# A change to a kernel

A Trainium2 kernel in Tile for eight cores. Each change is traced through the code before it is run; then its result is given, and at the end why.

## The inputs

From the reference program:

~~~python
D_MODEL = 1024
BATCH = 1
SEQ = 1024
DEPTH = 2
CHUNK = 64
HEAD_DIM = 64
A_Q_HEADS = 6
A_KV_HEADS = 2
A_GROUP = A_Q_HEADS // A_KV_HEADS
WINDOW = 128
A_PREV_CHUNKS = WINDOW // CHUNK - 1
A_BAND = (A_PREV_CHUNKS + 1) * CHUNK
B_HEADS = 6
B_QK_DIM = 32
B_V_DIM = 2 * B_QK_DIM
Q_BLOCK = 128
POOL_WINDOWS = (2, 4, 8, 16)
C_GROUPS = len(POOL_WINDOWS)
C_GROUP_DIM = 64
A_WIDTH = A_Q_HEADS * HEAD_DIM
B_WIDTH = B_HEADS * B_V_DIM
C_WIDTH = C_GROUPS * C_GROUP_DIM
MIX_WIDTH = A_WIDTH + B_WIDTH + C_WIDTH
IN_SPLITS = (A_Q_HEADS * HEAD_DIM, A_KV_HEADS * HEAD_DIM, A_KV_HEADS * HEAD_DIM,
             B_HEADS * 2 * B_QK_DIM, B_HEADS * 2 * B_QK_DIM, B_WIDTH, C_WIDTH)
IN_WIDTH = sum(IN_SPLITS)
IN_OFFSETS = tuple(int(v) for v in np.cumsum(IN_SPLITS)[:-1])
N_REL_BUCKETS = 32
REL_MAX_DISTANCE = 128
N_ATTN_HEADS = A_Q_HEADS + B_HEADS
D_FF = 2816
CONV_WIDTH = 3
LN_EPS = 1e-5
SUBLN_EPS = 1e-5
NEG_INF = -1e30
ALPHA = (2 * DEPTH) ** 0.25
def setup_float32(seed: int = 0) -> dict:
    key = jax.random.key(0)
    ks = jax.random.split(key, 24)
    f32 = jnp.float32
    nrm = lambda k, shape, sc: jax.random.normal(k, shape, f32) * sc
    return {
        'x': nrm(ks[0], (BATCH, SEQ, D_MODEL), 1.0),
        'w_in': nrm(ks[1], (DEPTH, D_MODEL, IN_WIDTH), D_MODEL ** -0.5),
        'a_sink': nrm(ks[2], (DEPTH, A_Q_HEADS), 0.5),
        'lam_q1': nrm(ks[3], (DEPTH, B_QK_DIM), 0.1),
        'lam_k1': nrm(ks[4], (DEPTH, B_QK_DIM), 0.1),
        'lam_q2': nrm(ks[5], (DEPTH, B_QK_DIM), 0.1),
        'lam_k2': nrm(ks[6], (DEPTH, B_QK_DIM), 0.1),
        'b_subln_g': 1.0 + nrm(ks[7], (DEPTH, B_V_DIM), 0.02),
        'c_pool_w': nrm(ks[8], (DEPTH, C_GROUPS, C_GROUP_DIM, C_GROUP_DIM), C_GROUP_DIM ** -0.5),
        'c_scale': 1.0 + nrm(ks[9], (DEPTH, C_WIDTH), 0.1),
        'w_o': nrm(ks[10], (DEPTH, MIX_WIDTH, D_MODEL), BETA * MIX_WIDTH ** -0.5),
        'ln1_g': 1.0 + nrm(ks[11], (DEPTH, D_MODEL), 0.02),
        'ln1_b': nrm(ks[12], (DEPTH, D_MODEL), 0.02),
        'w_up': nrm(ks[13], (DEPTH, D_MODEL, 2 * D_FF), D_MODEL ** -0.5),
        'conv_w': nrm(ks[14], (DEPTH, CONV_WIDTH, 2 * D_FF), CONV_WIDTH ** -0.5),
        'conv_b': nrm(ks[15], (DEPTH, 2 * D_FF), 0.02),
        'w_down': nrm(ks[16], (DEPTH, D_FF, D_MODEL), BETA * D_FF ** -0.5),
        'ln2_g': 1.0 + nrm(ks[17], (DEPTH, D_MODEL), 0.02),
        'ln2_b': nrm(ks[18], (DEPTH, D_MODEL), 0.02),
        'rel_bias': nrm(ks[19], (N_REL_BUCKETS, N_ATTN_HEADS), 0.5),
    }
def setup_float32(seed=0):
    import zlib
    import numpy as np
    out = dict(_drawn_inputs(seed))
    spreads = {}
    factors = {'a_sink': 8.0,
     'lam_q1': 8.0,
     'lam_k1': 3.223,
     'lam_q2': 3.785,
     'lam_k2': 3.257,
     'b_subln_g': 8.0,
     'conv_b': 6.463}
    for name, (base, spread) in spreads.items():
        noise = np.random.default_rng([zlib.crc32(name.encode()), seed]).standard_normal(out[name].shape)
        drawn = base * np.exp(spread * noise) if base else spread * noise
        out[name] = jnp.asarray(drawn.astype(out[name].dtype))
    for name, factor in factors.items():
        out[name] = (out[name] * factor).astype(out[name].dtype)
    return out
def setup_inputs():
    return {k: jnp.asarray(v).astype(jnp.bfloat16) for k, v in setup_float32(0).items()}
~~~

## The kernel

This version passes the check below. Parts that the changes do not touch are left out, as marked.

~~~python
import math
from contextlib import ExitStack
import numpy as np
import concourse.bass as bass
from concourse import mybir
from concourse.kernels.custom_comms.operand import DstId, remote_transfer
from concourse.libnrt import PhysicalAddress, get_dma_mask_from_physical, logical_to_physical_core_id
BF = mybir.dt.bfloat16
F32 = mybir.dt.float32
AF = mybir.ActivationFunctionType
ALU = mybir.AluOpType
AX = mybir.AxisListType
NP_BF = mybir.dt.np(BF) if hasattr(mybir.dt, "np") else None
ENG = {mybir.EngineType.PE, mybir.EngineType.Activation, mybir.EngineType.DVE, mybir.EngineType.Pool,
       mybir.EngineType.SP}
GROUP = [list(range(8))]
NEG = -1e30
ALPHA = 4.0 ** 0.25
FT = [(0, 128), (128, 128), (256, 96)]
def input_shard_spec():
    c = ("core_a", "core_b", "hbm")
    return {"w_down": (None, c, None)}
def _bucket(rel):
    n = np.abs(rel)
    large = 8 + (np.log(np.maximum(n, 1).astype(np.float32) / np.float32(8))
                 / np.float32(math.log(16)) * np.float32(8)).astype(np.int32)
    large = np.minimum(large, 15)
    return np.where(rel > 0, 16, 0) + np.where(n < 8, n, large)
# ... lines 29 to 34 left out
    two = np.concatenate([np.eye(64), np.eye(64)], 0)
# ... lines 36 to 51 left out
def kernel(tc, ins, outs):
# ... lines 53 to 60 left out
    with (
# ... lines 62 to 67 left out
        tc.tile_pool(name="dram", bufs=1, space=bass.MemoryType.DRAM) as dp,
        tc.manual_schedule(engines=ENG),
    ):
        def bank(b, nb=1, dt=F32):
            n = 512 * nb * (1 if dt == F32 else 2)
            return pp.tile([128, n], dt, name=f"b{b}", tag=f"b{b}_{nb}_{dt}", offset=2048 * b)
        class Coll:
            def __init__(self, outs_, sems):
                self.st, self.outs, self.got = ExitStack(), outs_, set()
                self.cc = self.st.enter_context(tc.collective(replica_groups=GROUP, shared_outs=outs_, sems=sems))
            def send(self, i, src, **kw):
                self.cc.remote_dma_broadcast_einops(self.outs[i], src, remote_sem=self.cc.sems[i], **kw)
            def acquire(self, i):
                self.got.add(i)
                self.cc.wait_inc(self.cc.sems[i], 16, acquire=[self.outs[i]])
            def close(self):
                for i in range(len(self.outs)):
                    if i not in self.got:
                        self.acquire(i)
                self.st.close()
        def open_kv():
            halall = ap.tile([128, 8, 320], BF, name="halall")
            kvall = ap.tile([128, 2, 8, 384], BF, name="kvall", tag="xa")
            return halall, kvall, Coll([halall[:], kvall[:, 0], kvall[:, 1]], 3)
        kvs = open_kv()
        rb = cp.tile([32, 12], BF, name="rb")
        nc.scalar.dma_start(out=rb[:], in_=ins["rel_bias"][:, :])
        ids = cp.tile([128, 704], BF, name="ids")
        nc.scalar.dma_start(out=ids[:], in_=d_id[:, :])
        oh = ids[0:32, 256:640]
        two = ids[:, 640:704]
        ident, anti = ids[:, 0:128], ids[0:64, 128:256]
        x_sb = ap.tile([128, 1024], BF, name="x_sb", tag="mixT")
        WG = ((384, 640), (1792, 2048), (1024, 1408), (1408, 1792), (0, 384), (640, 1024))
        def load_win(l, groups=WG, w=None):
            if w is None:
                w = wp.tile([128, 8, 2048], BF, name="w_in", tag="w_in")
            src = ins["w_in"][l].rearrange("(k p) n -> p k n", p=128)
            for a, b in groups:
                nc.sync.dma_start(out=w[:, :, a:b], in_=src[:, :, a:b])
            return w
# ... lines 109 to 112 left out
        flag = cp.tile([128, 3], F32, name="flag")
        sq_ = nc.gpsimd
        rb15 = cp.tile([128, 12], BF, name="rb15")
        warmj = cp.tile([128, 512], BF, name="junk")
# ... lines 117 to 119 left out
        misc = cp.tile([128, 256], F32, name="misc")
        sink = cp.tile([128, 2, 6], BF, name="sink")
        nc.sync.dma_start(out=sink[:], in_=ins["a_sink"][:, :].unsqueeze(0).to_broadcast([128, 2, 6]))
        lams = cp.tile([128, 4, 2, 32], BF, name="lams")
        rows = cp.tile([70, 128], BF, name="rows")
        cvr = cp.tile([8, 704], BF, name="cvr")
        wbd = cp.tile([128, 2, 2, 128], BF, name="wbd")
        nc.vector.memset(wbd[:].rearrange("p a b c -> p (a b c)").bitcast(F32), 0.0)
        def load_lams():
            nc.gpsimd.dma_start(out=misc[:], in_=d_misc[bass.ds(notfirst, 1), :, :].rearrange("o p f -> p (o f)"))
        def load_lam():
            for i, n in enumerate(("lam_q1", "lam_k1", "lam_q2", "lam_k2")):
                nc.sync.dma_start(out=lams[:, i], in_=ins[n][:, :].unsqueeze(0).to_broadcast([128, 2, 32]))
        def load_rows():
            for i in range(2):
                nc.sync.dma_start(out=wbd[64 * i:64 * i + 64, :, :, 64 * i:64 * i + 64].rearrange("p l t d -> p (l t) d"),
                              in_=ins["c_pool_w"][:, :, :, :].rearrange("l (t g) c d -> g c (l t) d", g=2)[i])
            nc.sync.dma_start(out=rows[64:68, :], in_=ins["c_scale"][:, :].rearrange("l (k p) -> (l k) p", p=128))
            nc.sync.dma_start(out=rows[68:70, 0:64], in_=ins["b_subln_g"][:, :])
            nc.sync.dma_start(out=rows[68:70, 64:128], in_=ins["b_subln_g"][:, :])
            for i, n in enumerate(("ln1_g", "ln1_b", "ln2_g", "ln2_b")):
                nc.sync.dma_start(out=rows[16 * i:16 * i + 16, :], in_=ins[n][:, :].rearrange("l (k p) -> (l k) p", p=128))
        gB = cp.tile([128, 1024], BF, name="gB")
        bB = cp.tile([128, 1024], BF, name="bB")
        def load_late():
            for gu in range(2):
                off = pid * 352 + 2816 * gu
                nc.sync.dma_start(out=cvr[0:6, 352 * gu:352 * gu + 352],
                                  in_=ins["conv_w"][:, :, :].rearrange("l i n -> (l i) n")[:, bass.ds(off, 352)])
                nc.sync.dma_start(out=cvr[6:8, 352 * gu:352 * gu + 352], in_=ins["conv_b"][:, bass.ds(off, 352)])
            nc.sync.dma_start(out=gB[:], in_=ins["ln2_g"][1:2, :].to_broadcast([128, 1024]))
            nc.sync.dma_start(out=bB[:], in_=ins["ln2_b"][1:2, :].to_broadcast([128, 1024]))
        def gate(dst, after):
            nc.gpsimd.tensor_copy(dst, after)
        def load_wo(l, after):
            wo = wp.tile([128, 8, 1024], BF, name="w_o", tag="w_o")
            gate(wo[:, 0, 0:1], after)
            nc.sync.dma_start(out=wo[:], in_=ins["w_o"][l].rearrange("(k p) n -> p k n", p=128))
            return wo
        def load_wu(l):
            wu = wp.tile([128, 8, 704], BF, name="w_up", tag="w_up")
            src = ins["w_up"][l].rearrange("(k p) n -> p k n", p=128)
            for gu in range(2):
                nc.sync.dma_start(out=wu[:, :, 352 * gu:352 * gu + 352],
                                  in_=src[:, :, bass.ds(pid * 352 + 2816 * gu, 352)])
            return wu
        def load_wd(l, after):
            wd = wp.tile([128, 3, 1024], BF, name="w_dn", tag="w_dn")
            gate(wd[:, 0, 0:1], after)
            nc.sync.dma_start(out=wd[:, 0:2, :], in_=ins["w_down"][l, 0:256, :].rearrange("(k p) n -> p k n", p=128))
            nc.sync.dma_start(out=wd[0:96, 2, :], in_=ins["w_down"][l, 256:352, :])
            return wd
        w_o, w_u, w_d = {}, {}, {}
        mhalf = cp.tile([128, 8], F32, name="mhalf")
        nc.vector.memset(mhalf[:], -0.5)
        junk = warmj
        mone = cp.tile([128, 2], F32, name="mone")
        nc.vector.memset(mone[:], -1.0)
        tiny = cp.tile([128, 2], F32, name="tiny")
        nc.vector.memset(tiny[:], 0.0)
        qbp = cp.tile([128, 6, 2, 2, 64], BF, name="qbp")
        nc.vector.memset(qbp[:].rearrange("p a b c d -> p (a b c d)").bitcast(F32), 0.0)
        akx = cp.tile([128, 2, 2, 384], BF, name="akx")
        nc.vector.memset(akx[:].rearrange("p a b c -> p (a b c)").bitcast(F32), 0.0)
        lamc = cp.tile([128, 2], F32, name="lamc")
        nc.vector.memset(lamc[:], 1.0)
        def warm(n, b=7):
            p = bank(b)
            for _ in range(n):
                nc.tensor.matmul(p[:], junk[:, 0:128], junk[:], start=True, stop=True)
        def table(f):
            nc.scalar.activation(tiny[:, 1:2], tiny[:, 0:1], f)
        def transpose_in(src, evac, b0):
            for j in range(4):
                p = bank(b0[j], 1, BF)
                for k in (2 * j, 2 * j + 1):
                    nc.tensor.transpose(p[:, (k - 2 * j) * 128:(k - 2 * j + 1) * 128], src[k // 4][:, k % 4 * 128:(k % 4 + 1) * 128], ident)
                evac(p, j)
        table(AF.Exp)
        warm(5)
        xT = ap.tile([128, 8, 128], BF, name="xT", tag="xT", bufs=2)
        def ev0(p, j):
            dst = xT[:, 2 * j:2 * j + 2, :].rearrange("p k s -> p (k s)")
            (nc.scalar.copy if j % 2 else nc.vector.tensor_copy)(dst, p[:, 0:256])
        transpose_in((x_sb[:, 0:512], x_sb[:, 512:1024]), ev0, (0, 1, 2, 3))
        p = bank(6)
        nc.tensor.matmul(p[0:12, 0:384], rb[:], oh, start=True, stop=True)
        lsb = cp.tile([12, 384], BF, name="lsb")
        nc.vector.tensor_copy(lsb[:], p[0:12, 0:384])
        ldr = dp.tile([12, 384], BF, name="ldr")
        nc.sync.dma_start(out=ldr[:], in_=lsb[:])
        load_win(0, WG[3:4], w_in[0])
        near = ap.tile([64, 12, 192], BF, name="near", tag="actT")
        lap = ldr[:]
        def load_near(h0):
            nc.sync.dma_start(out=near[:, h0:h0 + 6], in_=bass.AP(lap.tensor, lap.offset + 64 + h0 * 384, [[1, 64], [384, 6], [1, 192]]))
        load_near(0)
        load_near(6)
        warm(4)
        biasA = cp.tile([128, 6, 132], BF, name="biasA")
        biasB = cp.tile([128, 6, 1024], BF, name="biasB")
        tmpl = ap.tile([128, 2048], BF, name="tmpl", tag="xb")
        neg2 = float(np.array([NEG, NEG], dtype=c_id.dtype).view(np.float32)[0])
        nc.gpsimd.memset(tmpl[:, 0:1024].bitcast(F32), 0.0)
        nc.gpsimd.memset(tmpl[:, 1024:1472].bitcast(F32), neg2)
        rbf = cp.tile([128, 6], F32, name="rbf")
        nc.vector.tensor_copy(rbf[:], rb15[:, 6:12])
        def bias_far():
            for h in range(6):
                nc.vector.tensor_scalar_add(biasB[:, h, :], tmpl[:, bass.ds((7 - pid) * 64, 1024)], rbf[:, h:h + 1])
        def near_mm(g, h):
            p = bank((4, 5, 7)[g])
            nc.tensor.matmul(p[:, 0:384], anti, near[:, h:h + 2, :], start=True, stop=True)
            return p[:, 0:384].rearrange("p (a b) -> p a b", a=2)
        def bias_a():
            for g in range(3):
                p, hh = near_mm(g, 2 * g), slice(2 * g, 2 * g + 2)
                nc.vector.tensor_copy(biasA[64:128, hh, 0:128], p[64:128, :, 64:192])
                nc.vector.tensor_copy(biasA[0:64, hh, 0:64], p[0:64, :, 128:192])
                nc.vector.tensor_scalar_add(biasA[0:64, hh, 64:128], p[0:64, :, 64:128], flag[0:64, 2:3])
        def bias_b():
            for g in range(3):
                p = near_mm(g, 6 + 2 * g)
                nc.vector.tensor_copy(biasB[:, 2 * g:2 * g + 2, bass.ds(pid * 64 + 384, 192)], p)
        vec = cp.tile([128, 70], F32, name="vec")
        lam_init = [0.8 - 0.6 * math.exp(-0.3 * l) for l in range(2)]
        def vec_params():
            p = bank(7, 1, BF)
            nc.tensor.transpose(p[:, 0:70], rows[:, :], ident[0:70, 0:70])
            nc.vector.tensor_copy(vec[:], p[:, 0:70])
            nc.vector.tensor_scalar_mul(vec[:, 64:68], vec[:, 64:68], 1.0 / ALPHA)
            for l in range(2):
                nc.vector.tensor_scalar_mul(vec[:, 68 + l:69 + l], vec[:, 68 + l:69 + l],
                                            8.0 * (1.0 - lam_init[l]) / ALPHA)
        cv = cp.tile([128, 2, 3, 8], F32, name="cv")
        def conv_params():
            p = bank(6, 1, BF)
            for gu in range(2):
                for t, (o, n) in enumerate(FT):
                    i = gu * 3 + t
                    nc.tensor.transpose(p[0:n, i * 8:i * 8 + 8], cvr[:, 352 * gu + o:352 * gu + o + n], ident[0:8, 0:8])
            pv = p[:, 0:48].rearrange("p (g t c) -> p g t c", g=2, t=3)
            nc.vector.tensor_copy(cv[:, :, 0:2, :], pv[:, :, 0:2, :])
            nc.vector.tensor_copy(cv[0:96, :, 2, :], pv[0:96, :, 2, :])
        lt = cp.tile([128, 2, 2, 32], F32, name="lt")
        ls = cp.tile([128, 2, 2], F32, name="ls")
        neglam = cp.tile([128, 2], F32, name="neglam")
        def lam_params():
            for i in range(2):
                nc.vector.tensor_tensor(out=lt[:, i], in0=lams[:, 2 * i], in1=lams[:, 2 * i + 1], op=ALU.mult)
            nc.vector.tensor_reduce(out=ls[:], in_=lt[:], axis=AX.X, op=ALU.add)
            nc.scalar.activation(ls[:], ls[:], AF.Exp)
            nc.gpsimd.tensor_tensor(out=neglam[:], in0=ls[:, 1], in1=ls[:, 0], op=ALU.subtract)
            for l in range(2):
                nc.gpsimd.tensor_scalar_add(lamc[64:128, l:l + 1], neglam[64:128, l:l + 1], -lam_init[l])
        def stats(z):
            st = sm.tile([128, 3, 6], F32, name="st")
            mv = sm.tile([128, 2], F32, name="mv")
            for i, (t, c0, w_) in enumerate(z):
                nc.vector.bn_stats(out=st[:, i, :], in_=t[:, 0:w_])
            nc.vector.bn_aggr(out=mv[:], in_=st[:, 0:len(z), :].rearrange("p a b -> p (a b)"))
            return mv
        def layer_norm(z):
            mv = stats(z)
            rs = sm.tile([128, 2], F32, name="rsd")
            nc.vector.tensor_scalar_add(rs[:, 0:1], mv[:, 1:2], 1e-5 / ALPHA ** 2)
            nc.gpsimd.tensor_tensor(out=rs[:, 0:1], in0=rs[:, 0:1], in1=mhalf[:, 0:1], op=ALU.pow)
            nc.vector.scalar_tensor_tensor(out=rs[:, 1:2], in0=mv[:, 0:1], scalar=-1.0, in1=rs[:, 0:1],
                                           op0=ALU.mult, op1=ALU.mult)
            return mv, rs
        def normed(z, rs, dt):
            n = [wk.tile([128, 512], dt, name=f"nrm{h}", tag=f"nrm{h}", bufs=1) for h in range(2)]
            for i, (t, c0, w_) in enumerate(z):
                dst = n[c0 // 512][:, c0 % 512:c0 % 512 + w_]
                if i == 0:
                    nc.scalar.activation(dst, t[:, 0:w_], AF.Identity, bias=rs[:, 1:2], scale=rs[:, 0:1])
                else:
                    nc.vector.tensor_scalar(dst, t[:, 0:w_], rs[:, 0:1], rs[:, 1:2], op0=ALU.mult, op1=ALU.add)
            return n
        def ln_T(z, gcol, bcol, warmup, bs):
            mv, rs = layer_norm(z)
            warm(warmup)
            n = normed(z, rs, BF)
            xt = ap.tile([128, 8, 128], BF, name="xT", tag="xT", bufs=2)
            def ev(p, j):
                for k in (2 * j, 2 * j + 1):
                    src = p[:, (k - 2 * j) * 128:(k - 2 * j + 1) * 128]
                    g, b = vec[:, gcol + k:gcol + k + 1], vec[:, bcol + k:bcol + k + 1]
                    if j % 2:
                        nc.vector.tensor_scalar(xt[:, k, :], src, g, b, op0=ALU.mult, op1=ALU.add)
                    else:
                        nc.scalar.activation(xt[:, k, :], src, AF.Identity, bias=b, scale=g)
            transpose_in(n, ev, bs)
            return xt
        def residual(z, xt):
            for t, c0, w_ in z:
                for k in range(c0 // 128, (c0 + w_) // 128):
                    nc.tensor.matmul(t[:, k * 128 - c0:k * 128 - c0 + 128], xt[:, k, :], ident, start=(k * 128 == c0), stop=False,
                                     skip_group_check=True)
        for l in range(2):
            w = w_in[l]
            HK, HV, HC = 0, 128, 256
            KT, VB = 0, 384
            hal = ap.tile([128, 320], BF, name="hal")
            kv = ap.tile([128, 768], BF, name="kv")
            def projT(dst, cols):
                for k in range(8):
                    nc.tensor.matmul(dst, cols(k), xT[:, k, :], start=(k == 0), stop=(k == 7))
            def projR(dst, a, b):
                for k in range(8):
                    nc.tensor.matmul(dst, xT[:, k, :], w[:, k, a:b], start=(k == 0), stop=(k == 7))
            p = bank(6)
            projT(p[:, 0:128], lambda k: w[:, k, 384:512])
            projR(p[:, 128:256], 512, 640)
            nc.vector.tensor_copy(hal[:, HK:HK + 256], p[:, 0:256])
            cx = wk.tile([128, 2, 2, 80], F32, name="cx")
            p = bank(7)
            for j in range(2):
                projT(p[:, j * 128:(j + 1) * 128], lambda k: w[:, k, 1792 + 128 * j:1920 + 128 * j])
            pv = p[:, 0:256].rearrange("p (t s k) -> p t s k", t=2, s=2)
            nc.vector.tensor_copy(hal[:, HC:HC + 64].rearrange("p (s t k) -> p t s k", s=2, t=2), pv[:, :, :, 48:64])
            nc.scalar.copy(cx[:, :, :, 16:80], pv)
            halall, kvall, cc = kvs
            cc.send(0, hal[:], repeat="R p f -> S p R f")
            if l == 0:
                gate(w[:, 0, 0:1], hal[:, 0:1])
# ... lines 346 to 349 left out
            for g in range(2):
                for e in range(2):
                    nc.gpsimd.tensor_copy(akx[64 * e:64 * e + 64, g, e, :].rearrange("p (s k) -> p s k", s=2)[:, :, 0:64],
                                          hal[64 * g:64 * g + 64, HK:HK + 128].rearrange("p (s k) -> p s k", s=2))
            vpx = ap.tile([128, 2, 128], BF, name="vpx")
            nc.gpsimd.tensor_copy(vpx[0:64, 0, :], hal[0:64, HV:HV + 128])
            nc.gpsimd.tensor_copy(vpx[64:128, 1, :], hal[64:128, HV:HV + 128])
            if l == 0:
                warm(9, 3)
            p = bank(0)
            for j in range(3):
                projT(p[:, j * 128:(j + 1) * 128], lambda k: w[:, k, 1024 + 128 * j:1152 + 128 * j])
            nc.vector.tensor_copy(kv[:, KT:KT + 384], p[:, 0:384])
            cc.send(1, kv[:, KT:KT + 384], repeat="R p f -> S p R f")
            def v_proj():
                p = bank(1 + l)
                projR(p[:, 0:384], 1408, 1792)
                (nc.scalar.copy if l == 0 else nc.vector.tensor_copy)(kv[:, VB:VB + 384], p[:, 0:384])
                cc.send(2, kv[:, VB:VB + 384], repeat="R p f -> S p R f")
                cc.close()
            if l == 0:
                v_proj()
                load_lams()
                bias_a()
                bias_b()
            else:
                cc.acquire(0)
            hflat = halall[:].rearrange("p r f -> p (r f)")
            hk = ap.tile([128, 128], BF, name="hk")
            nc.vector.tensor_copy(hk[:, 0:64], hflat[:, bass.ds(prev * 320, 64)])
            nc.vector.tensor_copy(hk[:, 64:128], hflat[:, bass.ds(prev * 320 + notfirst * 64, 64)])
            for g in range(2):
                for e in range(2):
                    nc.vector.tensor_copy(akx[64 * e:64 * e + 64, g, e, 64:192], hk[64 * g:64 * g + 64, :])
            hv = bass.ds(prev * 320 + HV, 128)
            nc.vector.tensor_copy(vpx[64:128, 0, :], hflat[0:64, hv])
            nc.vector.tensor_scalar_mul(vpx[0:64, 1, :], hflat[64:128, hv], flag[64:128, 0:1])
            nc.vector.scalar_tensor_tensor(out=vpx[0:64, 1, :], in0=hflat[0:64, hv], scalar=flag[0:64, 1:2],
                                           in1=vpx[0:64, 1, :], op0=ALU.mult, op1=ALU.add)
            nc.vector.tensor_copy(biasA[:, :, 128], sink[:, l, :])
            qa = ap.tile([128, 3, 128], BF, name="qa")
            p = bank(2)
            for j in range(3):
                projT(p[:, j * 128:(j + 1) * 128], lambda k: w[:, k, 128 * j:128 * j + 128])
            nc.scalar.mul(qa[:].rearrange("p a b -> p (a b)"), p[:, 0:384], 0.125)
            mixT = ap.tile([128, 8, 128], BF, name="mixT", tag="mixT")
            s2 = wk.tile([128, 2, 2, 80], F32, name="s2")
            s4 = wk.tile([128, 2, 2, 80], F32, name="s4")
            s8 = wk.tile([128, 2, 80], F32, name="s8")
            s16 = wk.tile([128, 2, 80], F32, name="s16")
            mean = wk.tile([128, 2, 2, 64], F32, name="mean")
            yc = wk.tile([128, 2, 128], BF, name="yc")
            mi = misc[:, 0:256].rearrange("p (t s k) -> p t s k", t=2, s=2)
            eng = nc.gpsimd
            def ts(a):
                return a[:].rearrange("p t s k -> p (t s) k")
            def pool_c(part):
                if part == 0:
                    eng.tensor_scalar_mul(cx[:, :, 0, 0:16], hflat[:, bass.ds(prev * 320 + HC, 32)].rearrange("p (t k) -> p t k", t=2),
                                          flag[:, 0:1])
                    eng.tensor_copy(cx[:, :, 1, 0:16],
                                    hflat[:, bass.ds(prev * 320 + notfirst * 32 + HC, 32)].rearrange("p (t k) -> p t k", t=2))
                    eng.tensor_add(ts(s2)[:, :, 1:80], ts(cx)[:, :, 1:80], ts(cx)[:, :, 0:79])
                elif part == 1:
                    eng.tensor_add(ts(s4)[:, :, 3:80], ts(s2)[:, :, 3:80], ts(s2)[:, :, 1:78])
                    eng.tensor_add(s8[:, :, 7:80], s4[:, 1, :, 7:80], s4[:, 1, :, 3:76])
                elif part == 2:
                    eng.tensor_add(s16[:, :, 15:80], s8[:, :, 15:80], s8[:, :, 7:72])
                    eng.tensor_mul(mean[0:64, 0], s2[0:64, 0, :, 16:80], mi[0:64, 0])
                    eng.tensor_mul(mean[64:128, 0], s4[64:128, 0, :, 16:80], mi[64:128, 0])
                elif part == 3:
                    eng.tensor_mul(mean[0:64, 1], s8[0:64, :, 16:80], mi[0:64, 1])
                    eng.tensor_mul(mean[64:128, 1], s16[64:128, :, 16:80], mi[64:128, 1])
                    eng.tensor_sub(yc[:].rearrange("p t (s k) -> p (t s) k", s=2), ts(mean), ts(cx)[:, :, 16:80])
            p = bank(3)
            for j in range(3):
                projT(p[:, j * 128:(j + 1) * 128], lambda k: w[:, k, 640 + 128 * j:768 + 128 * j])
            qn = ap.tile([128, 3, 128], BF, name="qn")
            nc.vector.tensor_scalar_mul(qn[:].rearrange("p a b -> p (a b)"), p[:, 0:384], 32.0 ** -0.5)
            for b in range(4):
                e = nc.vector if b < 2 else nc.gpsimd
                e.tensor_copy(qbp[32 * b:32 * b + 32].rearrange("p (j h) s m q -> p j h s m q", h=2)[:, :, b // 2, :, b % 2, :],
                              qn[32 * b:32 * b + 32].rearrange("p j (s q) -> p j s q", s=2))
            nmA = sm.tile([128, 6], F32, name="nmA")
            sA = sm.tile([128, 6], F32, name="sA")
            pA = ap.tile([128, 6, 132], BF, name="pA")
            for g in range(2):
                s = bank(4 + g)
                for j in range(3):
                    h = 3 * g + j
                    o = s[:, j * 132:j * 132 + 129]
                    nc.tensor.matmul(o, ident, biasA[:, h, 0:129], start=True, stop=False, skip_group_check=True)
                    for u in range(2):
                        nc.tensor.matmul(o[64 * u:64 * u + 64, 0:128], qa[:, h // 2, 64 * u:64 * u + 64],
                                         akx[:, g, h % 2, 128 * u:128 * u + 128], start=False, stop=True, skip_group_check=True)
                sv = s[:, 0:396].rearrange("p (j m) -> p j m", j=3)[:, :, 0:129]
                nc.vector.tensor_reduce(out=nmA[:, 3 * g:3 * g + 3], in_=sv, axis=AX.X, op=ALU.max, negate=True)
                for j in range(3):
                    h = 3 * g + j
                    nc.scalar.activation(pA[:, h, 0:129], sv[:, j, :], AF.Exp, bias=nmA[:, h:h + 1],
                                         accum_out=sA[:, h:h + 1])
            if l == 1:
                v_proj()
            if l == 0:
                load_rows()
            if l == 0:
                w_o[0] = load_wo(0, kvall[:, 1, 0, 0:1])
                w_u[0] = load_wu(0)
                w_d[0] = load_wd(0, kvall[:, 1, 0, 0:1])
                load_late()
                w_in[1] = load_win(1)
            else:
                w_d[1] = load_wd(1, kvall[:, 1, 0, 0:1])
            nmB = sm.tile([128, 12], F32, name="nmB")
            sB = sm.tile([128, 12], F32, name="sB")
            rB = sm.tile([128, 12], F32, name="rB")
            ss = sm.tile([128, 6], F32, name="ss")
            wsb = [wk.tile([128, 8, 128], BF, name="ws", tag="sg") for _ in range(2)]
            for t in wsb:
                nc.gpsimd.memset(t[64:128, :, 0:64], 0.0)
            S, E, W, D = {}, {}, {}, {}
            def qk(i):
                h, lo = i // 2, i % 2
                S[i] = bank(3) if lo else bank(0, 2)
                for hf in range(2 - lo):
                    c0 = h // 2 * 128 + 64 * hf
                    nc.tensor.matmul(S[i][:, hf * 512:(hf + 1) * 512], qbp[:, h, 1 - lo].rearrange("p m q -> p (m q)"),
                                     kvall[:, 0, :, c0:c0 + 64], start=True, stop=True)
            def score(i):
                n = 512 if i % 2 else 1024
                sb_ = wk.tile([128, 1024], F32, name="sb_", tag="hc", bufs=3)
                nc.vector.tensor_tensor_reduce(out=sb_[:, 0:n], in0=S[i][:], in1=biasB[:, i // 2, 1024 - n:1024], scale=-1.0, scalar=3.0e38,
                                               op0=ALU.add, op1=ALU.min, accum_out=nmB[:, i:i + 1])
                S[i] = sb_
            def expo(i):
                n = 512 if i % 2 else 1024
                E[i] = wk.tile([128, 1024], BF, name=f"e{i % 2}", tag=f"ho{i % 2}")
                o, e = E[i][:, 0:n], S[i][:, 0:n]
                if i % 2 == 0:
                    o, e = o.rearrange("p (r s k) -> p s r k", r=8, s=2), e.rearrange("p (s r k) -> p s r k", r=8, s=2)
                nc.scalar.activation(o, e, AF.Exp, bias=nmB[:, i:i + 1], scale=-1.0, accum_out=sB[:, i:i + 1])
            def smalls(h):
                r, s_ = rB[:, 2 * h:2 * h + 2], sB[:, 2 * h:2 * h + 2]
                D[h] = wk.tile([128, 2, 64], BF, name="dg")
                if h < 5:
                    nc.gpsimd.tensor_tensor(out=r, in0=s_, in1=mone[:, 0:2], op=ALU.pow)
                    nc.gpsimd.tensor_scalar_mul(r, r, lamc[:, l:l + 1])
                    nc.gpsimd.tensor_tensor(out=D[h][:], in0=two.unsqueeze(1).to_broadcast([128, 2, 64]),
                                            in1=r.unsqueeze(2).to_broadcast([128, 2, 64]), op=ALU.mult)
                else:
                    nc.vector.reciprocal(r, s_)
                    for i in range(2):
                        nc.vector.tensor_scalar(D[h][:, i, :], two, r[:, i:i + 1], lamc[:, l:l + 1], op0=ALU.mult, op1=ALU.mult)
            def combine(h):
                W[h] = [bank((4 if h < 5 else 2) + i) for i in range(2)]
                for r in range(8):
                    nc.tensor.matmul(W[h][0][:, 64 * r:64 * r + 64], E[2 * h][:, 128 * r:128 * r + 128], D[h][:, 0, :], start=True, stop=True, skip_group_check=True)
                for r in range(8):
                    nc.tensor.matmul(W[h][1][0:64, 64 * r:64 * r + 64], E[2 * h + 1][:, 64 * r:64 * r + 64], D[h][:, 1, :],
                                     start=True, stop=True, skip_group_check=True)
            def evac0(h):
                nc.scalar.copy(wsb[h % 2][:, :, 64:128], W[h][0][:].rearrange("p (r k) -> p r k", r=8))
            def evac1(h):
                nc.vector.tensor_copy(wsb[h % 2][0:64, :, 0:64], W[h][1][0:64, :].rearrange("p (r k) -> p r k", r=8))
            def pv_mm(h):
                for r in range(8):
                    nc.tensor.matmul(OB(h), wsb[h % 2][:, r, :], kvall[:, 1, r, h * 64:h * 64 + 64], start=(r == 0), stop=(r == 7),
                                     skip_group_check=True)
            oBs = wk.tile([128, 384], BF, name="oBs")
            jk = wk.tile([128, 64], F32, name="jk")
            def OB(h):
                return oB5[:, 0:64] if h == 5 else oB[:, h * 64:h * 64 + 64]
            def square(h):
                nc.scalar.activation(jk[:], OB(h), AF.Square, accum_out=ss[:, h:h + 1])
            def rms_a(j):
                v = ss[:, 2 * j:2 * j + 2]
                nc.gpsimd.tensor_scalar_add(v, v, 64e-5)
                nc.gpsimd.tensor_tensor(out=v, in0=v, in1=mhalf[:, 0:2], op=ALU.pow)
            def rms_b(j):
                if j == 2:
                    nc.scalar.mul(oBs[:, 320:384], OB(5), ss[:, 5:6])
                    nc.vector.tensor_scalar_mul(oBs[:, 256:320], OB(4), ss[:, 4:5])
                    return
                nc.vector.tensor_tensor(out=oBs[:, 128 * j:128 * j + 128].rearrange("p (h d) -> p h d", h=2),
                                        in0=oB[:, 128 * j:128 * j + 128].rearrange("p (h d) -> p h d", h=2),
                                        in1=ss[:, 2 * j:2 * j + 2].unsqueeze(2).to_broadcast([128, 2, 64]), op=ALU.mult)
            def rms_c(j):
                p = bank(7, 1, BF)
                nc.tensor.transpose(p[:, 0:128], oBs[:, j * 128:(j + 1) * 128], ident)
                nc.scalar.activation(mixT[:, 3 + j, :], p[:, 0:128], AF.Copy, scale=vec[:, 68 + l:69 + l])
            def proj_o(ks):
                for h in range(2):
                    for k in ks:
                        nc.tensor.matmul(z[h][0][:], mixT[:, k, :], w_o[l][:, k, h * 512:(h + 1) * 512],
                                         start=False, stop=(k == 5), skip_group_check=True)
            rA = sm.tile([128, 6], F32, name="rA")
            oAs = wk.tile([128, 384], BF, name="oAs")
            pts = bank(6, 1, BF)
            ptS = wk.tile([128, 768], BF, name="ptS", bufs=1)
            def a_tr():
                for h in range(6):
                    nc.tensor.transpose(pts[:, h * 128:(h + 1) * 128], pA[:, h, 0:128], ident)
            def a_pv():
                for h in range(6):
                    for u in range(2):
                        nc.tensor.matmul(oA[64 * u:64 * u + 64, h * 64:h * 64 + 64], ptS[:, h * 128 + 64 * u:h * 128 + 64 * u + 64],
                                         vpx[:, u, h // 3 * 64:h // 3 * 64 + 64], start=True, stop=True, skip_group_check=True)
            qk(0)
            qk(1)
            a_tr()
            score(0)
            expo(0)
            nc.vector.tensor_copy(ptS[:], pts[:, 0:768])
            oA = bank(7)
            if l == 0:
                lam_params()
# ... lines 566 to 568 left out
            a_pv()
            warm(2, 2)
            nc.vector.reciprocal(rA[:], sA[:])
            nc.vector.tensor_tensor(out=oAs[:].rearrange("p (h d) -> p h d", h=6),
                                    in0=oA[:, 0:384].rearrange("p (h d) -> p h d", h=6),
                                    in1=rA[:].unsqueeze(2).to_broadcast([128, 6, 64]), op=ALU.mult)
            smalls(0)
            pool_c(0)
            qk(3)
            p = bank(2, 1, BF)
            for j in range(3):
                nc.tensor.transpose(p[:, j * 128:(j + 1) * 128], oAs[:, j * 128:(j + 1) * 128], ident)
            nc.scalar.mul(mixT[:, 0:3, :].rearrange("p a b -> p (a b)"), p[:, 0:384], 1.0 / ALPHA)
            def c_mm():
                p = bank(5)
                for t in range(2):
                    nc.tensor.matmul(p[:, t * 128:(t + 1) * 128], wbd[:, l, t, :], yc[:, t, :], start=True, stop=True)
                return p
            def c_ev(p):
                for t in range(2):
                    nc.scalar.activation(mixT[:, 6 + t, :], p[:, t * 128:(t + 1) * 128], AF.Copy,
                                         scale=vec[:, 64 + 2 * l + t:65 + 2 * l + t])
            oB = bank(6)
            for h in range(1, 6):
                score(2 * h)
                expo(2 * h)
                if h < 5:
                    qk(2 * h + 2)
                if h >= 2:
                    evac1(h - 2)
                    evac0(h - 2)
                if h == 5:
                    z = [(bank(0), 0, 512), (bank(1), 512, 512)]
                    residual(z, xT)
                    proj_o((0, 1))
                if h >= 2:
                    pv_mm(h - 2)
# ... lines 606 to 612 left out
                if h == 2:
                    xlb = ap.tile([128, 4, 8, 256], BF, name="xlb", tag="xb")
                    xl = [xlb[:, i] for i in range(4)]
                    xcc = Coll(xl, 4)
                combine(h - 1)
                if h < 5:
                    qk(2 * h + 3)
                smalls(h)
                if h < 4:
                    pool_c(h)
                if h == 4:
                    rms_a(0)
            evac0(4)
            evac1(4)
            rms_b(0)
            square(2)
            square(3)
            rms_a(1)
            combine(5)
            evac0(5)
            evac1(5)
            rms_c(0)
            cps = c_mm()
            pv_mm(4)
            proj_o((2,))
            square(4)
            oB5 = bank(4)
            pv_mm(5)
            square(5)
            rms_a(2)
            c_ev(cps)
            proj_o((3,))
            rms_b(1)
            rms_c(1)
            proj_o((6, 7))
            rms_b(2)
            rms_c(2)
            proj_o((4,))
            proj_o((5,))
            table(AF.Silu)
            x1T = ln_T(z, 8 * l, 16 + 8 * l, 10, (2, 3, 4, 5))
            for i in range(4):
                xcc.send(i, x1T[:, 2 * i:2 * i + 2, :].rearrange("p k s -> p (k s)"), repeat="R p f -> S p R f")
            xcc.close()
# ... lines 657 to 659 left out
            if l == 0:
                w_o[1] = load_wo(1, xl[3][:, 0, 0:1])
            wu, wd = w_u[l], w_d[l]
            actT = ap.tile([128, 3, 1024], BF, name="actT", tag="actT")
            PIECES = [(0, 512), (512, 256), (768, 128), (896, 128)]
            rbuf = ap.tile([128, 8192], BF, name="rbuf", tag="xa")
# ... lines 666 to 669 left out
            def up_mm(hp, t, gu, ks, hfs=(0, 1)):
                o, n = FT[t]
                for hf in hfs:
                    dst = hp[hf][0:n, :] if t == 2 else hp[0:n, hf * 512:(hf + 1) * 512]
                    for k in ks:
                        nc.tensor.matmul(dst, wu[:, k, 352 * gu + o:352 * gu + o + n],
                                         xl[k // 2][:, :, (k % 2) * 128 + 64 * hf:(k % 2) * 128 + 64 * hf + 64],
                                         start=(k == 0), stop=(k == 7), skip_group_check=True)
            hps, sgs, hcs, hos = {}, {}, {}, {}
            def stt(out, in0, c, in1):
                nc.vector.scalar_tensor_tensor(out=out, in0=in0, scalar=c, in1=in1, op0=ALU.mult, op1=ALU.add)
            def coef(t, gu):
                n = FT[t][1]
                return [cv[0:n, gu, t, 3 * l + i:3 * l + i + 1] for i in range(3)] + [cv[0:n, gu, t, 6 + l:7 + l]]
            def tap2(t, gu, h=None):
                n, c, hp = FT[t][1], coef(t, gu), hps[(t, gu)]
                if (t, gu) not in hcs:
                    hcs[(t, gu)] = wk.tile([128, 1024], F32, name="hc", tag="hc", bufs=3)
                    hos[(t, gu)] = wk.tile([128, 1024], BF, name=f"ho{gu}", tag=f"ho{gu}")
                hc = hcs[(t, gu)]
                if h is None:
                    nc.scalar.activation(hc[0:n, :], hp[0:n, :], AF.Identity, bias=c[3], scale=c[2])
                else:
                    nc.scalar.activation(hc[0:n, 512 * h:512 * h + 512], hp[h][0:n, :], AF.Identity, bias=c[3], scale=c[2])
# ... lines 694 to 709 left out
            def silu(t):
                n = FT[t][1]
                sgs[t] = wk.tile([128, 1024], BF, name="sg", tag="sg")
                nc.scalar.activation(sgs[t][0:n, :], hos[(t, 0)][0:n, :], AF.Silu)
            def gate_mul(t, a=0, b=1024):
                n = FT[t][1]
                nat = lambda v: v[0:n, a:b].rearrange("p (s r k) -> p s r k", r=8, k=64)
                nc.vector.tensor_tensor(out=actT[0:n, t, :].rearrange("p (r s k) -> p s r k", r=8, s=2)[:, a // 512:b // 512],
                                        in0=nat(sgs[t]), in1=nat(hos[(t, 1)]), op=ALU.mult)
# ... lines 719 to 750 left out
            sbuf = ap.tile([128, 8192], BF, name="sbuf", tag="xb")
            def down_mm(q0, y, per, c0, cn, ts):
                for r in range(q0, q0 + per):
                    o = (r - q0) * cn
                    for t in ts:
                        n = FT[t][1]
                        nc.tensor.matmul(y[o // 512][:, o % 512:o % 512 + cn], actT[0:n, t, r * 128:(r + 1) * 128],
                                         wd[0:n, t, c0:c0 + cn], start=(t == 0), stop=(t == 2), skip_group_check=True)
# ... lines 759 to 798 left out
            else:
                NP = 4
                yall = ap.tile([128, NP, 8, 1024 // NP], BF, name="yall", tag="xb")
                fcc = Coll([yall[:, q] for q in range(NP)], NP)
                mv = stats(z)
                rs = sm.tile([128, 1], F32, name="rsf")
                nc.vector.tensor_scalar_add(rs[:], mv[:, 1:2], 1e-5 / ALPHA ** 2)
                nc.gpsimd.tensor_tensor(out=rs[:], in0=rs[:], in1=mhalf[:, 0:1], op=ALU.pow)
                yo = ap.tile([128, 1024], BF, name="yo")
                n = [wk.tile([128, 512], F32, name=f"nrm{h}", tag=f"nrm{h}", bufs=1) for h in range(2)]
                def cen(q):
                    t, z0, w_ = z[max(0, q - 1)]
                    nc.vector.scalar_tensor_tensor(out=n[q // 2][:, q % 2 * 256:q % 2 * 256 + 256], in0=t[:, q * 256 - z0:q * 256 - z0 + 256],
                                                   scalar=mv[:, 0:1], in1=gB[:, q * 256:(q + 1) * 256], op0=ALU.subtract, op1=ALU.mult)
                def fin(q):
                    nc.vector.scalar_tensor_tensor(out=yo[:, q * 256:(q + 1) * 256], in0=n[q // 2][:, q % 2 * 256:q % 2 * 256 + 256],
                                                   scalar=rs[:, 0:1], in1=bB[:, q * 256:(q + 1) * 256], op0=ALU.mult, op1=ALU.add)
# ... lines 816 to 822 left out
                def phys(arm, rank):
                    return logical_to_physical_core_id(arm.logical - arm.logical % 8 + rank, arm.node_id_4, trn_type="TRN2")
                for arm in tc.SwitchCoreId([mybir.EngineType.Pool]):
# ... lines 826 to 833 left out
                    if r == 0:
                        n_inc = sum(bin(get_dma_mask_from_physical(phys(arm, q), dst)).count("1") for q in range(8))
                        for q in range(NP):
                            fcc.cc.wait_inc(fcc.cc.sems[q], n_inc, acquire=[yall[:, q]])
                fcc.got |= set(range(NP))
                fcc.close()
# ... lines 840 to 845 left out
~~~

## The check

Each version is built for the chip and then run in the instruction-level simulator with its race detector on. The run must end, and the outputs must be finite and agree with the reference within bounds. A version can fail by a data race, a semaphore race, a deadlock, NaN or inf, wrong values, a read of memory that it has not written, or a refusal by the build. The simulator fills memory that was never written with NaN and refuses most reads of bytes that still belong to an earlier tile. Tile gives a tile its slot at its first write; tiles of one tag take their slots in the order in which the code first writes them, while other ready work may be reordered; a deadlock over slots is found when the kernel is built.

## Change 1, to the kernel above

~~~diff
--- before.py
+++ after.py
@@ -181,6 +181,7 @@
         nc.vector.memset(qbp[:].rearrange("p a b c d -> p (a b c d)").bitcast(F32), 0.0)
         akx = cp.tile([128, 2, 2, 384], BF, name="akx")
         nc.vector.memset(akx[:].rearrange("p a b c -> p (a b c)").bitcast(F32), 0.0)
+        twl = cp.tile([128, 2, 64], BF, name="twl")
         lamc = cp.tile([128, 2], F32, name="lamc")
         nc.vector.memset(lamc[:], 1.0)
         def warm(n, b=7):
@@ -272,6 +273,7 @@
             nc.gpsimd.tensor_tensor(out=neglam[:], in0=ls[:, 1], in1=ls[:, 0], op=ALU.subtract)
             for l in range(2):
                 nc.gpsimd.tensor_scalar_add(lamc[64:128, l:l + 1], neglam[64:128, l:l + 1], -lam_init[l])
+                nc.gpsimd.tensor_scalar_mul(twl[:, l, :], two, lamc[:, l:l + 1])
         def stats(z):
             st = sm.tile([128, 3, 6], F32, name="st")
             mv = sm.tile([128, 2], F32, name="mv")
@@ -364,7 +366,7 @@
             def v_proj():
                 p = bank(1 + l)
                 projR(p[:, 0:384], 1408, 1792)
-                (nc.scalar.copy if l == 0 else nc.vector.tensor_copy)(kv[:, VB:VB + 384], p[:, 0:384])
+                nc.scalar.copy(kv[:, VB:VB + 384], p[:, 0:384])
                 cc.send(2, kv[:, VB:VB + 384], repeat="R p f -> S p R f")
                 cc.close()
             if l == 0:
@@ -387,6 +389,9 @@
             nc.vector.scalar_tensor_tensor(out=vpx[0:64, 1, :], in0=hflat[0:64, hv], scalar=flag[0:64, 1:2],
                                            in1=vpx[0:64, 1, :], op0=ALU.mult, op1=ALU.add)
             nc.vector.tensor_copy(biasA[:, :, 128], sink[:, l, :])
+            wsb = [wk.tile([128, 8, 128], BF, name="ws", tag="sg") for _ in range(2)]
+            for t in wsb:
+                nc.gpsimd.memset(t[64:128, :, 0:64], 0.0)
             qa = ap.tile([128, 3, 128], BF, name="qa")
             p = bank(2)
             for j in range(3):
@@ -448,25 +453,17 @@
                     h = 3 * g + j
                     nc.scalar.activation(pA[:, h, 0:129], sv[:, j, :], AF.Exp, bias=nmA[:, h:h + 1],
                                          accum_out=sA[:, h:h + 1])
-            if l == 1:
-                v_proj()
             if l == 0:
                 load_rows()
-            if l == 0:
                 w_o[0] = load_wo(0, kvall[:, 1, 0, 0:1])
                 w_u[0] = load_wu(0)
                 w_d[0] = load_wd(0, kvall[:, 1, 0, 0:1])
                 load_late()
                 w_in[1] = load_win(1)
-            else:
-                w_d[1] = load_wd(1, kvall[:, 1, 0, 0:1])
             nmB = sm.tile([128, 12], F32, name="nmB")
             sB = sm.tile([128, 12], F32, name="sB")
             rB = sm.tile([128, 12], F32, name="rB")
             ss = sm.tile([128, 6], F32, name="ss")
-            wsb = [wk.tile([128, 8, 128], BF, name="ws", tag="sg") for _ in range(2)]
-            for t in wsb:
-                nc.gpsimd.memset(t[64:128, :, 0:64], 0.0)
             S, E, W, D = {}, {}, {}, {}
             def qk(i):
                 h, lo = i // 2, i % 2
@@ -488,24 +485,19 @@
                 if i % 2 == 0:
                     o, e = o.rearrange("p (r s k) -> p s r k", r=8, s=2), e.rearrange("p (s r k) -> p s r k", r=8, s=2)
                 nc.scalar.activation(o, e, AF.Exp, bias=nmB[:, i:i + 1], scale=-1.0, accum_out=sB[:, i:i + 1])
-            def smalls(h):
-                r, s_ = rB[:, 2 * h:2 * h + 2], sB[:, 2 * h:2 * h + 2]
+            def recip(h):
+                nc.vector.reciprocal(rB[:, 2 * h:2 * h + 2], sB[:, 2 * h:2 * h + 2])
+            def diag(h, e):
                 D[h] = wk.tile([128, 2, 64], BF, name="dg")
-                if h < 5:
-                    nc.gpsimd.tensor_tensor(out=r, in0=s_, in1=mone[:, 0:2], op=ALU.pow)
-                    nc.gpsimd.tensor_scalar_mul(r, r, lamc[:, l:l + 1])
-                    nc.gpsimd.tensor_tensor(out=D[h][:], in0=two.unsqueeze(1).to_broadcast([128, 2, 64]),
-                                            in1=r.unsqueeze(2).to_broadcast([128, 2, 64]), op=ALU.mult)
-                else:
-                    nc.vector.reciprocal(r, s_)
-                    for i in range(2):
-                        nc.vector.tensor_scalar(D[h][:, i, :], two, r[:, i:i + 1], lamc[:, l:l + 1], op0=ALU.mult, op1=ALU.mult)
+                e.tensor_tensor(out=D[h][:], in0=twl[:, l, :].unsqueeze(1).to_broadcast([128, 2, 64]),
+                                in1=rB[:, 2 * h:2 * h + 2].unsqueeze(2).to_broadcast([128, 2, 64]), op=ALU.mult)
             def combine(h):
                 W[h] = [bank((4 if h < 5 else 2) + i) for i in range(2)]
                 for r in range(8):
-                    nc.tensor.matmul(W[h][0][:, 64 * r:64 * r + 64], E[2 * h][:, 128 * r:128 * r + 128], D[h][:, 0, :], start=True, stop=True, skip_group_check=True)
+                    nc.tensor.matmul(W[h][1][0:64, 64 * r:64 * r + 64], E[2 * h + 1][:, 64 * r:64 * r + 64], D[h][:, 1, :],
+                                     start=True, stop=True, skip_group_check=True)
                 for r in range(8):
-                    nc.tensor.matmul(W[h][1][0:64, 64 * r:64 * r + 64], E[2 * h + 1][:, 64 * r:64 * r + 64], D[h][:, 1, :],
+                    nc.tensor.matmul(W[h][0][:, 64 * r:64 * r + 64], E[2 * h][:, 128 * r:128 * r + 128], D[h][:, 0, :],
                                      start=True, stop=True, skip_group_check=True)
             def evac0(h):
                 nc.scalar.copy(wsb[h % 2][:, :, 64:128], W[h][0][:].rearrange("p (r k) -> p r k", r=8))
@@ -518,7 +510,7 @@
             oBs = wk.tile([128, 384], BF, name="oBs")
             jk = wk.tile([128, 64], F32, name="jk")
             def OB(h):
-                return oB5[:, 0:64] if h == 5 else oB[:, h * 64:h * 64 + 64]
+                return (oB4 if h == 4 else oB5)[:, 0:64] if h > 3 else oB[:, h * 64:h * 64 + 64]
             def square(h):
                 nc.scalar.activation(jk[:], OB(h), AF.Square, accum_out=ss[:, h:h + 1])
             def rms_a(j):
@@ -556,6 +548,8 @@
                                          vpx[:, u, h // 3 * 64:h // 3 * 64 + 64], start=True, stop=True, skip_group_check=True)
             qk(0)
             qk(1)
+            if l == 1:
+                v_proj()
             a_tr()
             score(0)
             expo(0)
@@ -572,7 +566,6 @@
             nc.vector.tensor_tensor(out=oAs[:].rearrange("p (h d) -> p h d", h=6),
                                     in0=oA[:, 0:384].rearrange("p (h d) -> p h d", h=6),
                                     in1=rA[:].unsqueeze(2).to_broadcast([128, 6, 64]), op=ALU.mult)
-            smalls(0)
             pool_c(0)
             qk(3)
             p = bank(2, 1, BF)
@@ -580,7 +573,7 @@
                 nc.tensor.transpose(p[:, j * 128:(j + 1) * 128], oAs[:, j * 128:(j + 1) * 128], ident)
             nc.scalar.mul(mixT[:, 0:3, :].rearrange("p a b -> p (a b)"), p[:, 0:384], 1.0 / ALPHA)
             def c_mm():
-                p = bank(5)
+                p = bank(7)
                 for t in range(2):
                     nc.tensor.matmul(p[:, t * 128:(t + 1) * 128], wbd[:, l, t, :], yc[:, t, :], start=True, stop=True)
                 return p
@@ -589,9 +582,13 @@
                     nc.scalar.activation(mixT[:, 6 + t, :], p[:, t * 128:(t + 1) * 128], AF.Copy,
                                          scale=vec[:, 64 + 2 * l + t:65 + 2 * l + t])
             oB = bank(6)
+            if l == 1:
+                w_d[1] = load_wd(1, kvall[:, 1, 0, 0:1])
             for h in range(1, 6):
                 score(2 * h)
                 expo(2 * h)
+                recip(h - 1)
+                diag(h - 1, nc.gpsimd)
                 if h < 5:
                     qk(2 * h + 2)
                 if h >= 2:
@@ -617,22 +614,23 @@
                 combine(h - 1)
                 if h < 5:
                     qk(2 * h + 3)
-                smalls(h)
                 if h < 4:
                     pool_c(h)
                 if h == 4:
                     rms_a(0)
-            evac0(4)
+            cps = c_mm()
             evac1(4)
             rms_b(0)
+            recip(5)
+            diag(5, nc.vector)
+            evac0(4)
             square(2)
             square(3)
             rms_a(1)
             combine(5)
+            evac1(5)
             evac0(5)
-            evac1(5)
-            rms_c(0)
-            cps = c_mm()
+            oB4 = bank(5)
             pv_mm(4)
             proj_o((2,))
             square(4)
@@ -641,13 +639,14 @@
             square(5)
             rms_a(2)
             c_ev(cps)
-            proj_o((3,))
+            rms_c(0)
+            proj_o((6, 7))
             rms_b(1)
             rms_c(1)
-            proj_o((6, 7))
+            proj_o((3,))
             rms_b(2)
+            proj_o((4,))
             rms_c(2)
-            proj_o((4,))
             proj_o((5,))
             table(AF.Silu)
             x1T = ln_T(z, 8 * l, 16 + 8 * l, 10, (2, 3, 4, 5))
~~~

### Trace

1. Hunks in order.
- `twl` [128,2,64] bf16 is new in `cp`, and `lam_params` writes `twl[:, l, :]` on gpsimd.
- `v_proj` evacuates on ScalarE in both layers.
- `wsb` (tag `sg`) and its memsets move ahead of the `qa` projection.
- The layer-1 calls `v_proj()` and `load_wd(1, ...)` leave the place after the A scores.
- `smalls` becomes `recip` (VectorE) and `diag` (gpsimd, or VectorE for h=5).
- `combine` fills bank 5 (or 3) before bank 4 (or 2).
- `OB(4)` moves from bank 6 columns 256:320 to `oB4`.
- Layer-1 `v_proj()` now follows `qk(0)` and `qk(1)`.
- `c_mm` moves from bank 5 to bank 7 and is issued earlier.
- `load_wd(1)` lands after `oB = bank(6)`.
- `recip` and `diag` of h-1 run at the top of trip h.
- The tail is reordered: `evac1` before `evac0`, `rms_c(0)` after `c_ev`, and the `proj_o` calls permuted.

2. Is `twl` written before its first read, with legal operands? `lam_params()` runs at l=0 after `expo(0)`. It writes `lamc[64:128, l]`, then all 128 partitions of `twl[:, l, :]`. `lamc[0:64]` comes from `nc.vector.memset(lamc[:], 1.0)`. Both layers' halves are written in that call, and the first reader, `diag(0)`, comes later in the loop. All operands are in SBUF, so gpsimd may take them. Rounding lambda to bf16 before the multiply adds at most about 2^-8 relative error to a factor that ended in bf16 anyway.

3. Does `recip(h-1)` read complete sums? It needs `sB[:, 2h-2:2h]`. The old `smalls(0)` stood before the loop and the old `smalls(h)` at the end of trip h, each reading the same pair. The new reads, at h=1 (pair 0,1) through h=5 (pair 8,9) and after the loop (pair 10,11), are all later than the old ones. `D[h-1]` is still written before `combine(h-1)`, and `D[5]` before `combine(5)`. The odd `expo` calls lie in left-out lines, but the old positions bound them.

4. Moved `wsb`: the previous holders of tag `sg` are the `sgs` tiles of the earlier layer's `silu`. Their readers are `gate_mul` calls of that layer, all traced earlier. No other printed `sg` tile falls between the old and new positions. The zeroed block `[64:128, :, 0:64]` is disjoint from both evacuations, as before.

5. Tail banks.
- `cps` takes bank 7. `oA`, its earlier printed user, was read into `oAs` before the loop. `c_ev(cps)` now precedes `rms_c(0)`, which takes bank 7 next.
- `yc` is finished by `pool_c(3)` in trip 3, before `c_mm`.
- `oB4 = bank(5)` follows `evac1(4)`, the reader of `W[4][1]`. `oB5 = bank(4)` follows `evac0(4)`. `combine(5)` uses banks 2 and 3.
- `rms_b(2)` reads `OB(4)` and `OB(5)` before `ln_T` takes banks 2 to 5.
- Each `proj_o(k)` follows the writer of its `mixT` slice: (6,7) after `c_ev`, 3 after `rms_c(0)`, 4 after `rms_c(1)`, 5 after `rms_c(2)`. k=5 is still last, carrying `stop=True`.

6. The moved `v_proj()` at l=1: which waits travel with it? Its body ends in
`cc.send(2, kv[:, VB:VB + 384], ...)` and `cc.close()`.
`close` loops over `self.outs` and calls `self.acquire(i)` for each i not in `got`. At l=1 only `cc.acquire(0)` has run, so `close` performs `acquire(1)` and `acquire(2)`. `acquire(1)` is `wait_inc(sems[1], 16, acquire=[kvall[:, 0]])`, the wait for every core's K block.

7. Who reads `kvall[:, 0]`? `qk(i)` has the moving operand `kvall[:, 0, :, c0:c0 + 64]`. For i=0, `h=0, lo=0`: two matmuls with c0=0 and 64, all eight ranks, into banks 0 and 1. For i=1, `lo=1`: one matmul with c0=0 into bank 3. Old order at l=1: `v_proj()` (acquires 1 and 2), then `qk(0)`, `qk(1)`. New order: `qk(0)`, `qk(1)`, then `v_proj()`. Three matmuls therefore read the gathered K before the wait for it.

8. Could another line supply the wait? From `cc.send(1, ...)` to `qk(0)` the printed text is complete, and its only acquire at l=1 is `cc.acquire(0)`, on semaphore 0 and `halall`. Semaphore 0 counts the first transfer only. That transfer's arrival says nothing about the later one: the Trainium skill's DMA page states that nothing orders DMAs across the 16 engines, and that the completion semaphore is the ordering available. The left-out lines 346 to 349 precede this core's own `send(1)`; a wait there for all eight senders would have every core waiting before its send. Lines 566 to 568 follow `qk`. At l=0 the fault does not arise, because `v_proj()` runs early and `close` precedes `qk(0)`.

9. Could dependency tracking insert the order? The writes to `kvall[:, 0]` on this core come from DMAs that eight cores issue. The local instruction standing for their arrival is the `wait_inc` with `acquire=[kvall[:, 0]]`. It is now traced after the reads, so tracking can only hold that acquire behind `qk(0)` and `qk(1)`; it cannot put them behind it. PE reaches them after the query projections and A scores, work that takes no input from semaphore 1. Even if the bytes have usually landed by then, no edge joins the remote writes to the matmul reads.

10. What would be read if a peer were late? `kvall` shares tag `xa` with layer 0's `rbuf`, so the slot could show old bytes. That makes a stale-read report possible. It depends on timing or on how the shared outputs are booked, whereas the missing order holds on every schedule.

11. Remaining points of the move. `v_proj` uses `bank(2)` at l=1; the `qa` evacuation has read the old bank 2 tile, and `qk(0)` and `qk(1)` hold banks 0, 1 and 3. The ScalarE PSUM-to-SBUF copy is legal. `load_wd(1, kvall[:, 1, 0, 0:1])` now follows `close`, so its gate reads acquired bytes. `pv_mm` reads `kvall[:, 1]` only after `acquire(2)`.

12. Ranking. The `twl`, bank and tail edits close. Certain on every schedule is the layer-1 read of `kvall[:, 0]` by `qk(0)` and `qk(1)`, unordered with the eight cores' remote writes. The expected first failure is the race detector reporting those reads. A stale or unwritten read, or a builder refusal of a read before acquire, are the lesser alternatives.

Verdict before the run: it fails with a data race (chance of passing: 7 in 100).

### Result

The version failed with a data race.

~~~text
concourse.bass_interp.WorkerRaceCondition: Worker process crashed during simulation: 1 (exit code 1), 2 (exit code 1), 3 (exit code 1), 4 (exit code 1), 5 (exit code 1), 6 (exit code 1), 7 (exit code 1), 8 (exit code 1)
Worker 1 raised bass_rust.RaceCondition: Multi-core race on kvall_1311: prior op issued by core 1, current op issued by core 0 (detected on core 0)
READ(kvall_1311) without proper synchronization with prior op WRITE(kvall_1311) that updates collective_4_88 to 20, but this READ only waited on collective_4_88 >= 16.
Prior Instruction I-1435 :  PL RemoteDMABroadcastHostgenTriggerAnt wait:S[DVE_88]>=147 out=[dt.bfloat16@kvall_1311_set:[[6144, 128], [1, 3072]]] in=[dt.bfloat16@kv_1362_set:[[768, 128], [1, 384]]] contiguous_bytes=768 remote_sem=105 remote_sem_name=collective_4_88 local_sem_update=SyncUpdate(sync_type='semaphore', id=109, ant_name='DMAHOSTGEN0_88', update_mode='sem-add-imm', update_value=16, update_reg=None) src_stride_d=0 src_stride_i=262144 src_stride_j=0 dst_stride_s=768 dst_stride_i=262144 dst_stride_j=0 dim_i=128 dim_j=1 dst_shared=False cce=0 cce_dtype=0 replica_group_size=8 port_peer_on [cut]
Current Instruction I-1559 :  PE Matmult wait:S[DMAHOSTGEN0_88]>=80 out=[dt.float32@b0_1558_set:[[1024, 128], [1, 512]]] in=[dt.bfloat16@kvall_1311_set:[[6144, 128], [384, 8], [1, 64]], dt.bfloat16@qbp_161_set+128:[[1536, 128], [1, 128]]] start_tensor_calc=True stop_tensor_calc=True tile_size=(128, 128) tile_position=(0, 0) ldweights=False  layer=timed_kernel
Prior Instruction Traceback:
File "kernel.py", line 365, in kernel
cc.send(1, kv[:, KT:KT + 384], repeat="R p f -> S p R f")
File "kernel.py", line 79, in send
self.cc.remote_dma_broadcast_einops(self.outs[i], src, remote_sem=self.cc.sems[i], **kw)
~~~

## Trying a fix

Steps 6 to 9 found this fault. Core 1's `cc.send(1, ...)`, I-1435, raises `collective_4_88` to 20; core 0's bank-0 matmul, I-1559, waited only for 16. The repair declares semaphore 1's acquire before `qk(0)` and leaves `v_proj()` where the change put it.

~~~diff
--- before.py
+++ after.py
@@ -547,4 +547,6 @@
                         nc.tensor.matmul(oA[64 * u:64 * u + 64, h * 64:h * 64 + 64], ptS[:, h * 128 + 64 * u:h * 128 + 64 * u + 64],
                                          vpx[:, u, h // 3 * 64:h // 3 * 64 + 64], start=True, stop=True, skip_group_check=True)
+            if l == 1:
+                cc.acquire(1)
             qk(0)
             qk(1)
~~~

`acquire(1)` makes the later reads of `kvall[:, 0]` wait for all eight senders, and `got` keeps `close` from counting it twice. Every core issues `send(1)` before its own `qk(0)`, so no wait cycle forms; `acquire(0)` already precedes `send(2)`. `kvall[:, 1]` is still acquired before its readers. The remaining risk is a fault hidden behind the first, in the tail's bank reuse, the moved `wsb` slots or the rounding of `twl`. Chance of passing: 86 in 100.

The patched version passed the check.

The run confirms that with `cc.acquire(1)` ahead of `qk(0)` the check passes with every hunk of change 1 kept; the patched version was not run on a chip. This cures the fault. It gives up no part of the change, but `v_proj()`'s projection, and with it `send(2)`, now stands on PE behind matmuls that wait for K. `load_wd(1, ...)` and `pv_mm` already follow `close`. No run tested another hunk alone.

## Why change 1 failed

The deciding rule, settled from the tools' source, is that `wait_inc` declares a gain and, of the reads and writes of its `acquire=` buffer, only the later ones wait for it. Before the change, `v_proj()` with its `cc.close()` stood ahead of `qk(0)`, so the declaration for `kvall[:, 0]` came before its readers.

On a chip this is harm too (not run): nothing makes the matmul wait for the peers' K, and the Trainium skill's DMA page gives the full completion count as the ordering, so a late peer leaves stale K in the scores.

The trace in hindsight. The forecast before the run of change 1 was right. Steps 6 and 7 decided it. By default `wait_inc` executes nothing. Lines 346 to 349 stay unseen, but the result shows that no wait there covered the read. Step 9's "The local instruction standing for their arrival is the `wait_inc`" needs a gloss: it is a declaration, and the wait falls on later reads and writes of the buffer. Step 6's "the wait for every core's K block" is loose in the same way, since a declaration executes nothing. The conclusions of steps 6, 8 and 9 stand. Step 10's stale read was not reported; the run stopped at the race. Step 3 left the odd `expo` calls to unseen lines. The patched version keeps all of change 1 and passed.

To carry over. When a change moves an acquire, alone or inside a call such as a collective's `close`, or moves a use of a gathered buffer, list the acquires and check that every read or write of each buffer that needs the arrival still stands after its own acquire, in each layer separately.
